# A change to a kernel

A Trainium2 kernel in raw Bass. Each change is traced through the code before it is run; then its result is given, and at the end why.

## The inputs

From the reference program:

~~~python
D_MODEL = 1024
BATCH = 1
SEQ = 512
DEPTH = 1
HGRN_HEADS = 8
HGRN_DK = 128
HGRN_DV = 128
HGRN_WIDTH = HGRN_HEADS * HGRN_DK
HGRN_CHUNK = 64
CONV_CH = D_MODEL // 2
CONV_WIDTH = 31
N_EXPERTS = 16
N_GROUPS = 4
EXPERTS_PER_GROUP = N_EXPERTS // N_GROUPS
TOP_K = 2
EXPERT_FF = 512
IN_COLS = 4 * HGRN_WIDTH + 2 * CONV_CH + 2 * D_MODEL
EPS = 1e-6
kernel_name = "hgrn2_conformer_gated_moe_adaln"
_drawn_inputs = setup_inputs
def setup_inputs(seed: int = 0) -> dict:
    key = jax.random.key(seed)
    ks = jax.random.split(key, 24)
    f32 = jnp.float32
    def nrm(k, shape, scale):
        return jax.random.normal(k, shape, f32) * scale
    H_DV = HGRN_HEADS * HGRN_DV
    return {
        "x": nrm(ks[0], (BATCH, SEQ, D_MODEL), 1.0),
        "c": nrm(ks[1], (BATCH, D_MODEL), 1.0),
        "w_ada": nrm(ks[2], (DEPTH, D_MODEL, 6 * D_MODEL), 0.5 * D_MODEL ** -0.5),
        "b_ada": nrm(ks[3], (DEPTH, 6 * D_MODEL), 0.02),
        "norm_mix_g": 1.0 + nrm(ks[4], (DEPTH, D_MODEL), 0.02),
        "w_in": nrm(ks[5], (DEPTH, D_MODEL, IN_COLS), D_MODEL ** -0.5),
        "hgrn_lb_logits": nrm(ks[6], (DEPTH, HGRN_WIDTH), 0.5),
        "hgrn_onorm_g": 1.0 + nrm(ks[7], (DEPTH, HGRN_HEADS, HGRN_DV), 0.02),
        "w_o_hgrn": nrm(ks[8], (DEPTH, H_DV, D_MODEL), H_DV ** -0.5),
        "conv_w": nrm(ks[9], (DEPTH, CONV_WIDTH, CONV_CH), CONV_WIDTH ** -0.5),
        "conv_b": nrm(ks[10], (DEPTH, CONV_CH), 0.02),
        "conv_ln_g": 1.0 + nrm(ks[11], (DEPTH, CONV_CH), 0.02),
        "conv_ln_b": nrm(ks[12], (DEPTH, CONV_CH), 0.02),
        "w_o_conv": nrm(ks[13], (DEPTH, CONV_CH, D_MODEL), CONV_CH ** -0.5),
        "w_out": nrm(ks[14], (DEPTH, D_MODEL, D_MODEL), D_MODEL ** -0.5),
        "norm_ffn_g": 1.0 + nrm(ks[15], (DEPTH, D_MODEL), 0.02),
        "w_router": nrm(ks[16], (D_MODEL, N_EXPERTS), D_MODEL ** -0.5),
        "router_bias": nrm(ks[17], (N_EXPERTS,), 0.01),
        "w_gate_e": nrm(ks[18], (DEPTH, N_EXPERTS, D_MODEL, EXPERT_FF), D_MODEL ** -0.5),
        "w_up_e": nrm(ks[19], (DEPTH, N_EXPERTS, D_MODEL, EXPERT_FF), D_MODEL ** -0.5),
        "w_down_e": nrm(ks[20], (DEPTH, N_EXPERTS, EXPERT_FF, D_MODEL), EXPERT_FF ** -0.5),
        "final_norm_g": 1.0 + nrm(ks[21], (D_MODEL,), 0.02),
    }
def setup_inputs(seed=0):
    import zlib
    import numpy as np
    out = dict(_drawn_inputs(seed))
    spreads = {}
    factors = {'norm_mix_g': 4.899,
     'hgrn_onorm_g': 22.958,
     'conv_b': 34.136,
     'conv_ln_g': 51.424,
     'conv_ln_b': 64.0,
     'final_norm_g': 7.608,
     'norm_ffn_g': 8.0,
     'router_bias': 8.0}
    for name, (base, spread) in spreads.items():
        noise = np.random.default_rng([zlib.crc32(name.encode()), seed]).standard_normal(out[name].shape)
        drawn = base * np.exp(spread * noise) if base else spread * noise
        out[name] = __import__('jax').numpy.asarray(drawn.astype(out[name].dtype))
    for name, factor in factors.items():
        out[name] = (out[name] * factor).astype(out[name].dtype)
    return out
~~~

## The kernel

This version passes the check below. Parts that the changes do not touch are left out, as marked.

~~~python
from contextlib import ExitStack
import concourse.bass as bass
from concourse import mybir
import numpy as np
F32 = mybir.dt.float32
F32R = mybir.dt.float32r
I32 = mybir.dt.int32
ACT = mybir.ActivationFunctionType
ALU = mybir.AluOpType
AX = mybir.AxisListType
P = 128
T = 512
D = 1024
KT = D // P
TT = T // P
# ... lines 16 to 19 left out
CT = CC // P
CW = 31
PADW = CW - 1
NE = 16
FF = 512
EPS = 1e-6
CHW = 256
NUNIT = QH * TT
NLEV = 7
LANES = 3
GT = 2
JS = P // GT
MAXR = 11
NPOS = LANES * MAXR
# ... lines 34 to 40 left out
C_CW, C_CB, C_LG, C_LB2, C_WR = 48, 48 + CT * CW, 52 + CT * CW, 56 + CT * CW, 60 + CT * CW
C_ALL = C_WR + KT * NE
K_ID, K_ONE, K_MD, K_MC, K_MV, K_TRI, K_IO = 0, 128, 256, 384, 512, 640, 768
K_W4, K_VAL = K_IO + P, K_IO + P + 4
K_ALL = K_VAL + 2 * TT
# ... lines 46 to 58 left out
def trunk_kernel(nc, xT, x, cols, consts, masks, w_ada, b_ada_row, w_in, w_o_hgrn, w_o_conv,
# ... lines 60 to 72 left out
    with ctx:
# ... lines 74 to 80 left out
        def at(name, where, shape, dt=F32, plus=0):
            return nc.alloc_sbuf_tensor_at(name, shape, dt, offset=placed[where] + plus)
# ... lines 83 to 89 left out
        h_hi = at("h_hi", "HT", [P, KT, T], F32R)
        h_lo = at("h_lo", "HT", [P, KT, T], F32R, 16384)
# ... lines 92 to 114 left out
        xt_t = at("xt_t", "ON0", [P, KT, T])
        xsq = at("xsq", "CS", [P, KT, T])
# ... lines 117 to 119 left out
        cact32 = at("cact32", "TMP", [P, KT, 32])
        on_hi = [at("on0_hi", "ON0", [P, QH, T], F32R), at("on1_hi", "Q", [P, QH, T], F32R)]
        on_lo = [at("on0_lo", "ON0", [P, QH, T], F32R, 8192), at("on1_lo", "V", [P, QH, T], F32R)]
        mb_t = [at("mb0", "F", [P, 4, T]), at("mb1", "K", [P, 4, T])]
        m_hi = at("m_hi", "CS", [P, KT, T], F32R)
        m_lo = at("m_lo", "TOT", [P, KT, T], F32R)
        ada_acc = at("ada_acc", "UACC", [P, 4, D])
        ada_p = [at("ada_p0", "DG", [P, 4, T]), at("ada_p1", "ST", [P, 4, T])]
        rows = at("rows", "ON0", [P, 4, D])
        x2_t = at("x2_t", "Q", [P, TT, D])
        h2_t = at("h2_t", "F", [P, TT, D])
        h2T = at("h2T", "TOT", [P, KT, T])
        gffn = at("gffn", "TMP", [P, D])
        cols_t = at("cols_t", "COLS", [P, C_ALL])
        con_t = at("con_t", "CONST", [P, K_ALL])
# ... lines 135 to 141 stand in the diff
        eps_c = at("eps_c", "SMALL", [P, 1], F32, 224)
        nst = at("nst", "SMALL", [P, 8], F32, 256)
        wsel = at("wsel", "SMALL", [P, 2, TT], F32, 288)
        nsq = at("nsq", "SMALL", [P, TT, 4], F32, 448)
        gi = at("gi", "SMALL", [P, 1], I32, 704)
        si = at("si", "SMALL", [P, 1], I32, 736)
        jobs_i = at("jobs_i", "TABLE", [P, NPOS + 1], I32)
        idx_s = at("idx_s", "TABLE", [P, NPOS], I32, TBL)
        idx_g = at("idx_g", "TABLE", [P, NPOS], I32, 2 * TBL)
        part = at("part", "SMALL", [P, 1], F32, 320)
        eps32 = at("eps32", "SMALL", [P, 1], F32, 384)
        ada_s = at("ada_s", "SMALL", [P, 8], F32, 352)
        rb_t = at("rb_t", "SMALL", [P, NE], F32, 768)
        spacer = [at(f"spacer{i}", "SMALL", [P, 1], F32, 832 + 32 * i) for i in range(2)]
        warm = at("warm", "SMALL", [P, 1], F32, 896)
# ... lines 157 to 163 left out
        heT = at("heT", "F", [P, KT // GT, P], F32, 4096)
        sg_t = at("sg_t", "F", [P, FG], F32, 6144)
        a_t = at("a_t", "F", [P, FG], F32, 7168)
        aT = at("aT", "K", [P, 4 // GT, P])
        gfin = at("gfin", "TMP", [P, D])
        fin = [at("fin0", "HT", [P, 2, D]), at("fin1", "HT", [P, 2, D], F32, 8192),
               at("fin2", "HT", [P, 2, D], F32, 16384), at("fin3", "HT", [P, 2, D], F32, 24576)]
# ... lines 171 to 177 stand in the diff
        ha = ctx.enter_context(nc.psum_tensor("ha", [P, 4, 512], F32))
        ident = con_t[:, K_ID:K_ID + P]
        ones = con_t[:, K_ONE:K_ONE + P]
        mean_d = con_t[:, K_MD:K_MD + P]
        mean_c = con_t[:, K_MC:K_MC + P]
        mean_v = con_t[:, K_MV:K_MV + P]
        tri = con_t[:, K_TRI:K_TRI + P]
        sem = lambda name: ctx.enter_context(nc.semaphore(name))
        s_par = sem("params_loaded")
        s_par2 = sem("masks_loaded")
        s_xt = [sem(f"xT_half{i}_loaded") for i in range(2)]
        s_ada = [sem(f"ada_piece{i}_loaded") for i in range(8)]
        s_raw = [sem(f"raw_chunk_loaded{i}") for i in range(2)]
        s_hi = sem("chunk_hi_done")
# ... lines 192 to 260 left out
        s_h2w = sem("h2_written")
        s_h2p = sem("h2_transposed")
        s_h2c = sem("h2T_copied")
        s_lg = sem("logits_done")
        s_sc = sem("router_scores")
# ... lines 266 to 272 stand in the diff
        s_ix = sem("index_table_done")
        s_ig = sem("gather_indices_done")
        s_jb = sem("job_table_done")
        s_er = [[sem(f"expert_lane{s}_chunk{c}_loaded") for c in range(6)] for s in range(LANES)]
        s_gc = sem("gather_index_copied")
        s_g = sem("tokens_gathered")
        s_xp = sem("tokens_transposed")
        s_he = sem("tokens_copied")
# ... lines 281 to 292 left out
        s_sp = [sem(f"spacer{i}_set") for i in range(2)]
# ... lines 294 to 305 left out
        def bank_of(s):
            return ha[:, s - 2, :] if s in (2, 3) else proj[:, s % 2, :]
# ... lines 308 to 376 left out
        def _(sp):
            sp.dma_start(cols_t[:, :], cols).then_inc(s_par, 16)
            sp.dma_start(con_t[:, :], consts).then_inc(s_par, 16)
            xTv = xT.rearrange("(k p) t -> p k t", p=P)
            wa = w_ada[0].rearrange("(k p) n -> p k n", p=P)
            def ada_first(b):
                for h in range(2):
                    i, c0 = 2 * b + h, D * (b % 2) + T * (b // 2)
                    sp.dma_start(ada_w[i][:, :, :], wa[:, 4 * h:4 * h + 4, c0:c0 + T]).then_inc(s_ada[i], 16)
# ... lines 386 to 396 left out
            for n in range(NCH):
# ... lines 398 to 403 left out
                if chunks[n] == ("wo", 1):
                    sp.wait_ge(s_ml, KT)
                    sp.dma_start(gffn[:, :], g_ffn.broadcast_to([P, D])).then_inc(s_gf, 16)
# ... lines 407 to 420 left out
            for c in range(3):
                expert_load(sp, NE - 1, 1, c)
            tile_ready(sp, len(steps) - 1)
            for c in range(3, 6):
                expert_load(sp, NE - 1, 1, c)
# ... lines 426 to 432 stand in the diff
                sp.wait_ge(s_er[2][c], 16)
            sp.wait_ge(s_jb, 1)
            e2 = sp.value_load(jobs_i[0:1, 2 * MAXR:2 * MAXR + 1], min_val=0, max_val=NE - 1)
            with sp.If(e2 == 1):
                for c in range(6):
# ... lines 438 to 441 left out
            last = last_round(sp)
            with sp.Fori(1, last + 1) as r:
                now = [sp.value_load(jobs_i[0:1, bass.ds(r + MAXR * s, 1)], min_val=0, max_val=NE - 1) for s in range(LANES)]
                old = [sp.value_load(jobs_i[0:1, bass.ds(r + (MAXR * s - 1), 1)], min_val=0, max_val=NE - 1) for s in range(LANES)]
                for s, cs in ((0, (0, 1, 2, 3)), (1, (0, 1, 2, 3)), (0, (4, 5)), (2, (0, 1, 2, 3)), (1, (4, 5)), (2, (4, 5))):
                    with sp.If(now[s] == old[s]):
                        for c in cs:
                            sp.wait_ge(s_gt if c < 2 else s_up if c < 4 else s_dn, r * LANES + (s - LANES + 1))
                            expert_load(sp, now[s], s, c, 16)
                    with sp.Else():
                        for c in cs:
                            sp.wait_ge(s_gt if c < 2 else s_up if c < 4 else s_dn, r * LANES + (s - LANES + 1))
                            expert_load(sp, now[s], s, c)
            sp.wait_ge(s_ys, last * (16 * LANES) + (16 * LANES + 16))
# ... lines 456 to 462 left out
        def _(pe):
            def mm3(outap, a_hi, a_lo, b_hi, b_lo, first, last):
                pe.matmul(outap, a_hi, b_hi, start=first, stop=False)
                pe.matmul(outap, a_hi, b_lo, start=False, stop=False)
                return pe.matmul(outap, a_lo, b_hi, start=False, stop=last)
# ... lines 468 to 495 left out
            pe.matmul(pp[:, 0:T], mean_d, xsq[:, 0, :], start=True, stop=True).then_inc(s_p0, 1)
# ... lines 497 to 615 left out
            for s, (kind, tile, n, t) in enumerate(steps):
# ... lines 617 to 623 left out
                if kind in ("iv", "wo"):
                    a_hi, a_lo = (h_hi, h_lo) if kind == "iv" else (m_hi, m_lo)
                    for j in range(2):
                        tk = slice(P * (2 * t + j), P * (2 * t + j) + P)
                        for k in range(KT):
                            if kind == "wo" and tile == 0 and j == 0:
                                pe.wait_ge(s_ml, k + 1)
                            mm = mm3(bank[:, CHW * j:CHW * (j + 1)], a_hi[:, k, tk], a_lo[:, k, tk],
                                     hi[:, k, :], lo[:, k, :], k == 0, k == KT - 1)
                else:
                    kk = CT if kind == "yb" else KT
# ... lines 635 to 658 left out
            def h2_transpose(tt):
# ... lines 660 to 663 left out
                    pe.wait_ge(s_h2c, tt - 1)
                for k in range(KT):
                    mm = pe.transpose(ha[:, 2 * (tt % 2) + k // 4, P * (k % 4):P * (k % 4) + P],
                                      h2_t[:, tt, P * k:P * k + P], ident)
# ... lines 668 to 677 stand in the diff
            h2_transpose(2)
# ... lines 679 to 708 stand in the diff
            def ff_half(r, s, c, out_ps):
                pe.wait_ge(s_er[s][c], r * 16 + (32 if s == 2 else 16))
                w = expert_view(s, c)
                for k in range(4):
                    kb = 4 * (c % 2) + k
                    j_, c_ = kb // (KT // GT), kb % (KT // GT)
                    for i in range(GT):
                        mm = pe.matmul(out_ps[JS * i:JS * i + JS, 0:FG], heT[:, c_, JS * j_:JS * j_ + JS],
                                       w[:, k, FG * i:FG * i + FG], start=(kb == 0), stop=(kb == KT - 1))
                return mm
            def gate(j, r, s, first=False):
                pe.wait_ge(s_he, j + 1)
                if not first:
                    pe.wait_ge(s_sg, j)
                ff_half(r, s, 0, proj[:, 0, :])
                ff_half(r, s, 1, proj[:, 0, :]).then_inc(s_gt, 1)
            def up(j, r, s, first=False):
                if not first:
                    pe.wait_ge(s_a, j)
                ff_half(r, s, 2, proj[:, 1, :])
                ff_half(r, s, 3, proj[:, 1, :]).then_inc(s_up, 1)
            def act_t(j, first=False):
                pe.wait_ge(s_a, j + 1)
                if not first:
                    pe.wait_ge(s_at, j)
                for c in range(4 // GT):
                    mm = pe.transpose(ha[:, 0, P * c:P * c + P], a_t[:, P * c:P * c + P], ident)
                mm.then_inc(s_ad, 1)
            def down(j, r, s, first=False):
                pe.wait_ge(s_at, j + 1)
                if not first:
                    pe.wait_ge(s_y, j)
                for c in (4, 5):
                    pe.wait_ge(s_er[s][c], r * 16 + (32 if s == 2 else 16))
                    w = expert_view(s, c)
                    for k in range(2):
                        fb = 2 * (c - 4) + k
                        i_, c_ = fb // (4 // GT), fb % (4 // GT)
                        for i in range(GT):
                            mm = pe.matmul(ha[JS * i:JS * i + JS, 1, 0:DG_], aT[:, c_, JS * i_:JS * i_ + JS],
                                           w[:, k, DG_ * i:DG_ * i + DG_], start=(fb == 0), stop=(fb == 3))
                mm.then_inc(s_dn, 1)
            def lane(j, r, s, back, first=False, second=False):
                gate(j, r, s, first)
                if not first:
                    act_t(j - 1, second)
                up(j, r, s, first)
# ... lines 756 to 762 stand in the diff
            with pe.Fori(1, last + 1) as r:
                for s in range(LANES):
                    lane(r * LANES + s, r, s, r if s else r - 1)
            act_t(last * LANES + (LANES - 1))
            down(last * LANES + (LANES - 1), last, LANES - 1)
# ... lines 768 to 770 left out
        def _(act):
            act.wait_ge(s_par, 16 * 2)
            act.activation(cact[:, :], cols_t[:, C_C:C_C + 8], ACT.Sigmoid).then_inc(s_cs, 1)
            for k in range(KT):
# ... lines 775 to 800 left out
            act.activation(rst[:, :], pp[:, 0:T], ACT.Sqrt, bias=eps_c[:, 0:1]).then_inc(s_sq0, 1)
            load_table(ACT.Sigmoid, 1)
# ... lines 803 to 814 left out
            def evacuate(s, kind, tile, n, t):
                bank = bank_of(s)
                if kind == "cb":
                    tile_ready(act, s)
                    act.activation(acc[:, tile, :], bank, ACT.Sigmoid).then_inc(s_free[s % 2], 1)
                elif kind == "fz":
# ... lines 821 to 825 left out
                    act.activation(f_t[:, tile % QH, :], bank, ACT.Sigmoid).then_inc(s_free[s % 2], 1)
                elif kind in ("iv", "og"):
# ... lines 828 to 831 left out
                    act.activation(tmp[:, tmp_no[s] % 2, :], bank, ACT.Sigmoid).then_inc(s_sig, 1)
                elif kind == "gb":
# ... lines 834 to 840 left out
                    act.activation(mb_t[tile // 4][:, tile % 4, :], bank, ACT.Sigmoid).then_inc(s_free[s % 2], 1)
                elif kind == "ga":
# ... lines 843 to 847 left out
                    act.activation(tmp[:, tmp_no[s] % 2, :], bank, ACT.Sigmoid).then_inc(s_free[s % 2], 1)
# ... lines 849 to 871 left out
            def ada_load(g):
# ... lines 873 to 877 left out
                col = 2 * D + T * (g // 2)
                act.dma_start(ada_p[g % 2][:, :, :], wa[:, 4 * (g % 2):4 * (g % 2) + 4, col:col + T]).then_inc(s_ap[g % 2], 16)
            def item(what):
# ... lines 881 to 894 left out
                elif what == ("ln", 1):
                    act.wait_ge(s_l1, 2)
                    act.wait_ge(s_hl, KT)
                    act.activation(rst[:, :], pp[:, 512:1024], ACT.Sqrt, bias=eps_c[:, 0:1]).then_inc(s_la, 1)
                elif what == ("ln", 2):
                    for ct in range(CT):
                        act.wait_ge(s_ld, 3 + ct)
                        act.activation(usq[:, ct, :], acc[:, ct, :], ACT.Sigmoid,
                                       scale=cols_t[:, C_LG + ct:C_LG + ct + 1],
                                       bias=cols_t[:, C_LB2 + ct:C_LB2 + ct + 1]).then_inc(s_la, 1)
# ... lines 905 to 928 left out
            act.activation(nst[:, 4:8], nst[:, 0:4], ACT.Sqrt, scale=1.0 / D, bias=eps_c[:, 0:1]).then_inc(s_xs, 1)
            load_table(ACT.Sigmoid, 3)
            def h2T_copy(tt):
                act.wait_ge(s_h2p, tt + 1)
                act.activation(h2T[:, :, P * tt:P * tt + P],
                               ha[:, 2 * (tt % 2):2 * (tt % 2) + 2, :].rearrange("p a (k n) -> p (a k) n", n=P),
                               ACT.Copy).then_inc(s_h2c, 1)
            for tt in range(TT):
                act.wait_ge(s_h2, tt + 1)
                act.dma_start(h2_dram[P * tt:P * (tt + 1), :], h2_t[:, tt, :]).then_inc(s_h2w, 16)
# ... lines 939 to 946 stand in the diff
                if not first:
                    act.wait_ge(s_a, j)
                act.activation(sg_t[:, :], proj[:, 0, 0:FG], ACT.Silu).then_inc(s_sg, 1)
            def tokens_out(j, first=False):
                act.wait_ge(s_xp, j + 1)
# ... lines 952 to 957 stand in the diff
                silu(s, s == 0)
                tokens_out(s + 1)
            last = last_round(act)
            with act.Fori(1, last + 1) as r:
                for s in range(LANES):
                    silu(r * LANES + s)
                    tokens_out(r * LANES + (s + 1))
            load_table(ACT.Sqrt, 5)
            for tt in range(TT):
# ... lines 967 to 969 left out
                act.activation(fsq[:, :], fin[tt][:, 1, :], ACT.Square, accum_out=nst[:, tt:tt + 1]).then_inc(s_fa, 1)
                act.wait_ge(s_fa, 2 * tt + 1)
                act.activation(nst[:, 4 + tt:5 + tt], nst[:, tt:tt + 1], ACT.Sqrt, scale=1.0 / D,
                               bias=eps_c[:, 0:1]).then_inc(s_fa, 1)
        @block.vector
        def _(dve):
# ... lines 976 to 978 left out
            for i in range(GT):
                dve.memset(part[JS * i:JS * i + JS, :], float(i - GT)).then_inc(s_pt, 1)
            dve.wait_ge(s_par, 16 * 2)
            dve.tensor_tensor(lbc[:, 0:8], cols_t[:, C_LB:C_LB + 8], cols_t[:, C_LB:C_LB + 8],
# ... lines 983 to 986 left out
            dve.tensor_tensor(lbc[:, 0:8], lbc[:, 8:16], lbc[:, 8:16], ALU.subtract).then_inc(s_lb, 1)
            dve.wait_ge(s_lb, 3)
            dve.tensor_scalar(lbc[:, 8:16], lbc[:, 0:8], -1.0, 1.0, ALU.mult, ALU.add).then_inc(s_lb, 1)
            dve.wait_ge(s_cs, 1)
# ... lines 991 to 996 stand in the diff
                if n:
                    dve.wait_ge(s_lo, n)
                dve.tensor_tensor(w_lo[:, n % 2, :], w_raw[:, n % 2, :], w_hi[:, n % 2, :].bitcast(F32),
                                  ALU.subtract).then_inc(s_lo, 1)
# ... lines 1001 to 1011 left out
            dve.reciprocal(rst[:, :], rst[:, :]).then_inc(s_rdone, 1)
            def mod_columns(g):
                dve.wait_ge(s_acp, 2 * g + 2)
                dve.tensor_reduce(ada_s[:, :], pp[:, :].rearrange("p (q j r) -> p q j r", j=4, r=32)[:, :, :, 0], AX.X,
                                  ALU.add).then_inc(s_as, 1)
                dve.wait_ge(s_as, g + 1)
                dve.tensor_tensor(mod1[:, :].rearrange("p (a k) -> p a k", a=2)[:, :, 4 * g:4 * g + 4],
                                  ada_s[:, :].rearrange("p (a k) -> p a k", a=2),
                                  cols_t[:, C_BADA:C_BADA + 16].rearrange("p (a k) -> p a k", a=2)[:, :, 4 * g:4 * g + 4],
                                  ALU.add).then_inc(s_md, 1)
                dve.wait_ge(s_md, 2 * g + 1)
                dve.scalar_tensor_tensor(mod1[:, 8 + 4 * g:12 + 4 * g], mod1[:, 8 + 4 * g:12 + 4 * g], 1.0,
                                         cols_t[:, C_GMIX + 4 * g:C_GMIX + 4 * g + 4],
# ... lines 1025 to 1053 left out
            def evacuate(s, kind, tile, n, t):
# ... lines 1055 to 1076 left out
                elif kind == "iv":
# ... lines 1078 to 1080 left out
                    c0 = CHW * ((tile // 2) % 2)
# ... lines 1082 to 1106 left out
                elif kind == "wo":
# ... lines 1108 to 1113 left out
                    c0 = CHW * (tile // 2)
                    r2 = rst[:, :].rearrange("p (a n) -> p a n", a=2)
                    dve.tensor_tensor(r2, bank.rearrange("p (a n) -> p a n", a=2),
                                      rows[:, 0:1, c0:c0 + CHW].broadcast_to([P, 2, CHW]), ALU.mult).then_inc(free, 1)
# ... lines 1118 to 1120 left out
                    if tile == 3:
# ... lines 1122 to 1126 left out
                        dve.wait_ge(s_mp, KT)
# ... lines 1128 to 1150 left out
            def item(what):
# ... lines 1152 to 1159 left out
                elif what[0] == "lev":
# ... lines 1161 to 1168 left out
                    dve.copy_predicated(dst, msk.broadcast_to([P, NUNIT, 64 // m, m]),
                                        pp[:, :].rearrange("p (u b m) -> p u b m", u=NUNIT, m=m)).then_inc(s_st, 1)
# ... lines 1171 to 1177 left out
                    dve.tensor_tensor(qv, qv, tv.broadcast_to([P, 1024 // m, m]), ALU.mult).then_inc(s_qu, 1)
                elif what[0] == "x2":
# ... lines 1180 to 1182 left out
                    for c in (1, 2):
                        dec = tot[NLEV][:, :].rearrange("p (h c) -> p h c", c=TT)[:, :, c:c + 1]
                        dve.wait_ge(s_ss, 5 * qd + 2 * c - 1)
                        dve.tensor_tensor(ss_t[:, c, :].rearrange("p (h n) -> p h n", h=QH),
                                          ss_t[:, c - 1, :].rearrange("p (h n) -> p h n", h=QH),
                                          dec.broadcast_to([P, QH, DK]), ALU.mult).then_inc(s_ss, 1)
                        dve.wait_ge(s_ss, 5 * qd + 2 * c)
                        dve.tensor_tensor(ss_t[:, c, :], ss_t[:, c, :], ha[:, c, :], ALU.add).then_inc(s_ss, 1)
                elif what[0] == "x4":
                    dve.wait_ge(s_rt, what[1] + 1)
                    dve.reciprocal(osq[:, 0, :], osq[:, 0, :]).then_inc(s_ri, 1)
# ... lines 1194 to 1198 left out
                elif what == ("ln", 1):
                    dve.wait_ge(s_la, 2)
                    dve.reciprocal(rst[:, :], rst[:, :]).then_inc(s_ld, 1)
# ... lines 1202 to 1204 left out
                elif what == ("ln", 2):
                    for ct in range(CT):
                        dve.wait_ge(s_la, 3 + ct)
                        dve.tensor_scalar(acc[:, ct, :], acc[:, ct, :], cols_t[:, C_LG + ct:C_LG + ct + 1],
                                          cols_t[:, C_LB2 + ct:C_LB2 + ct + 1], ALU.mult, ALU.add).then_inc(s_ld, 1)
# ... lines 1210 to 1226 left out
            def ada_half(g):
                col = T * (g // 2)
# ... lines 1229 to 1260 left out
            dve.tensor_reduce(nst[:, 0:4], nsq[:, :, :], AX.X, ALU.add).then_inc(s_nr, 1)
            dve.wait_ge(s_xs, 4 * TT + 1)
            dve.reciprocal(nst[:, 4:8], nst[:, 4:8]).then_inc(s_n2, 1)
            dve.wait_ge(s_n2, 2)
            dve.wait_ge(s_xg, 8)
            for tt in range(TT):
                dve.scalar_tensor_tensor(h2_t[:, tt, :], h2_t[:, tt, :], nst[:, 4 + tt:5 + tt], rows[:, 1, :],
                                         ALU.mult, ALU.add).then_inc(s_h2, 1)
            n_r = [0]
            def go(ins):
                n_r[0] += 1
                ins.then_inc(s_r, 1)
            def settle():
                dve.wait_ge(s_r, n_r[0])
            def r(i, a=0, b=TT * NE):
                return rt[:, i, a:b]
            def four(ap):
                return ap.rearrange("p (g e) -> p g e", e=4)
            def col(ap):
                return ap.rearrange("p (g o) -> p g o", o=1)
            def tt_(o, a, b, op):
                go(dve.tensor_tensor(o, a, b, op))
            def by_tt(ap):
                return ap.rearrange("p (a e) -> p a e", a=TT)
# ... lines 1285 to 1295 stand in the diff
            mx, mn = r(2, 0, 32), r(2, 32, 64)
            tt_(col(mx), pairs[:, :, 0:1], pairs[:, :, 1:2], ALU.max)
            tt_(col(mn), pairs[:, :, 0:1], pairs[:, :, 1:2], ALU.min)
            settle()
            top_, low, mid, second = [r(3, 16 * a, 16 * a + 16) for a in range(4)]
            halves = lambda ap, i: ap.rearrange("p (g two) -> p g two", two=2)[:, :, i:i + 1]
            tt_(col(top_), halves(mx, 0), halves(mx, 1), ALU.max)
            tt_(col(low), halves(mx, 0), halves(mx, 1), ALU.min)
            tt_(col(mid), halves(mn, 0), halves(mn, 1), ALU.max)
            settle()
            tt_(second, low, mid, ALU.max)
            tt_(four(r(6)), v, col(top_).broadcast_to([P, 16, 4]), ALU.is_equal)
            settle()
            gs, geq, geqw, gone = [r(4, 16 * a, 16 * a + 16) for a in range(4)]
            tt_(gs, top_, second, ALU.add)
            tt_(four(r(7)), four(r(6)), w4.broadcast_to([P, 16, 4]), ALU.mult)
            tt_(four(r(9)), v, col(second).broadcast_to([P, 16, 4]), ALU.is_equal)
            settle()
            largest(r(5, 0, 4), four(gs))
            largest(r(5, 16, 32), four(r(7)))
            settle()
            tt_(four(geq), four(gs), col(r(5, 0, 4)).broadcast_to([P, 4, 4]), ALU.is_equal)
            tt_(four(r(8)), four(r(7)), col(r(5, 16, 32)).broadcast_to([P, 16, 4]), ALU.is_equal)
            settle()
            tt_(four(geqw), four(geq), w4.broadcast_to([P, 4, 4]), ALU.mult)
            tt_(r(10), r(9), r(8), ALU.is_gt)
            settle()
            largest(r(5, 4, 8), four(geqw))
            tt_(four(r(11)), four(r(10)), w4.broadcast_to([P, 16, 4]), ALU.mult)
            settle()
            tt_(four(gone), four(geqw), col(r(5, 4, 8)).broadcast_to([P, 4, 4]), ALU.is_equal)
            largest(r(5, 32, 48), four(r(11)))
            settle()
            tt_(four(r(12)), four(r(11)), col(r(5, 32, 48)).broadcast_to([P, 16, 4]), ALU.is_equal)
            gsel = col(gone).broadcast_to([P, 16, 4])
            tt_(four(r(13)), four(r(8)), gsel, ALU.mult)
            settle()
# ... lines 1333 to 1359 stand in the diff
            settle()
            go(dve.tensor_scalar(nb, nb, 1.0 / JS, ROUND, ALU.mult, ALU.add))
            go(dve.tensor_scalar(div, div, ROUND, None, ALU.add))
            settle()
            go(dve.tensor_scalar(nb, nb, -ROUND, None, ALU.add))
            go(dve.tensor_scalar(div, div, -ROUND, None, ALU.add))
            settle()
# ... lines 1367 to 1373 stand in the diff
            ids = rt[:, 28, 0:NPOS]
            ide = rt[:, 29, 0:NPOS]
            off_ = rt[:, 30, 0:MAXR]
            skip = rt[:, 31, 0:MAXR]
            lane_ = lambda ap, s: ap[:, MAXR * s:MAXR * (s + 1)]
            tt_(start, incl, nb, ALU.subtract)
            tt_(rt[:, 25:27, :], twice(slot), rt[:, 13:15, :], ALU.mult)
            go(dve.scalar_tensor_tensor(off_, steps_r, 3.0, njobs.broadcast_to([P, MAXR]), ALU.mult, ALU.is_lt))
            go(dve.tensor_scalar(behind, njobs, -1.0, None, ALU.add))
            settle()
            start_b = start.rearrange("p (o e) -> p o e", o=1)
            tt_(by_tt(job), by_tt(div), start_b.broadcast_to([P, TT, NE]), ALU.add)
            go(dve.tensor_reduce(r(18, 0, 8), rt[:, 25:27, :].rearrange("p c (a e) -> p (c a) e", e=NE), AX.X, ALU.add))
            go(dve.tensor_reduce(n_rounds, off_, AX.X, ALU.add))
            go(dve.scalar_tensor_tensor(lane_(ids, 1), steps_r, -1.0, behind.broadcast_to([P, MAXR]), ALU.mult, ALU.add))
            settle()
# ... lines 1390 to 1400 stand in the diff
            go(dve.scalar_tensor_tensor(off_, steps_r, 1.0, third.broadcast_to([P, MAXR]), ALU.mult, ALU.is_ge))
            go(dve.tensor_scalar(skip, steps_r, first, third, ALU.is_ge, ALU.mult))
            settle()
            tt_(lane_(ide, 2), lane_(ids, 2), off_, ALU.subtract)
            tt_(lane_(ids, 0), steps_r, skip, ALU.add)
            settle()
            go(dve.scalar_tensor_tensor(lane_(ids, 2), off_, 64.0, lane_(ids, 2), ALU.mult, ALU.add))
            go(dve.tensor_copy(ide[:, 0:2 * MAXR], ids[:, 0:2 * MAXR]))
            settle()
# ... lines 1410 to 1417 stand in the diff
            go(dve.tensor_reduce(rt[:, 12, 0:NPOS], ge, AX.X, ALU.add))
            settle()
            go(dve.tensor_scalar(jobs_i[:, 0:NPOS], rt[:, 12, 0:NPOS], -1.0, None, ALU.add))
# ... lines 1421 to 1426 stand in the diff
            go(dve.scalar_tensor_tensor(rt[:, 11, 0:NPOS], table, float(GT), part[:, 0:1].broadcast_to([P, NPOS]),
                                        ALU.mult, ALU.add))
            settle()
            tt_(idx_s[:, :], rt[:, 10, 0:NPOS], rt[:, 11, 0:NPOS], ALU.add)
            settle()
            dve.tensor_single_scalar(idx_g[:, :], idx_s[:, :], GT * T - 1, ALU.bitwise_and).then_inc(s_ig, 1)
            for i in range(1, GT):
                tk = slice(JS * i, JS * i + JS)
                go(dve.tensor_copy(rows[tk, 3, 0:DG_], rows[tk, 3, DG_ * i:DG_ * i + DG_]))
            settle()
            def product(j, first=False):
                dve.wait_ge(s_sg, j + 1)
                dve.wait_ge(s_up, j + 1)
                if not first:
                    dve.wait_ge(s_ad, j)
                dve.tensor_tensor(a_t[:, :], proj[:, 1, 0:FG], sg_t[:, :], ALU.mult).then_inc(s_a, 1)
            def act_out(j, first=False):
                dve.wait_ge(s_ad, j + 1)
                if not first:
# ... lines 1446 to 1451 left out
            def lane(j, first=False, second=False):
                if not first:
                    act_out(j - 1, second)
                product(j, first)
                if not first:
                    y_out(j - 1)
            for s in range(LANES):
                lane(s, s == 0, s == 1)
            last = last_round(dve)
            with dve.Fori(1, last + 1) as rr:
                for s in range(LANES):
                    lane(rr * LANES + s)
            act_out(last * LANES + (LANES - 1))
            y_out(last * LANES + (LANES - 1))
            dve.wait_ge(s_gl, 16)
            for tt in range(TT + 1):
                if tt < TT:
                    dve.wait_ge(s_fl[tt], 16)
                    dve.scalar_tensor_tensor(fin[tt][:, 0, :], fin[tt][:, 0, :], wsel[:, 0, tt:tt + 1], x2_t[:, tt, :],
# ... lines 1471 to 1474 left out
                if tt:
                    q = tt - 1
                    dve.wait_ge(s_fa, 2 * q + 2)
                    dve.reciprocal(nst[:, 4 + q:5 + q], nst[:, 4 + q:5 + q]).then_inc(s_fr, 1)
# ... lines 1479 to 1483 left out
        def _(pool):
            pool.dma_start(rb_t[:, :], router_bias.broadcast_to([P, NE])).then_inc(s_ys, 16)
# ... lines 1486 to 1502 left out
            for s, (kind, tile, n, t) in enumerate(steps):
# ... lines 1504 to 1513 left out
                for what in SLOT.get(s, ()):
                    if what[0] == "lev" and what[2] > 0:
# ... lines 1516 to 1525 left out
                        pool.tensor_tensor(kv, kv, tv.broadcast_to([P, 1024 // m, m]), ALU.mult).then_inc(s_ku, 1)
# ... lines 1527 to 1529 left out
                    pool.tensor_tensor(o_t[:, h, :], o_t[:, h, :], og_t[:, h, :], ALU.mult).then_inc(s_oo, 1)
                if (1, QH - 1) in O_NORM.get(s, ()):
                    pool.wait_ge(s_cl, CT)
                    pool.memset(ada_acc[:, :, :], 0.0).then_inc(s_az, 1)
# ... lines 1534 to 1545 stand in the diff
            def scatter(j, at_):
                pool.wait_ge(s_ys, j * 16 + 16)
                pool.tensor_copy(si[:, :], idx_s[:, bass.ds(at_, 1)]).then_inc(s_yc, 1)
                pool.wait_ge(s_yc, j + 1)
                pool.wait_ge(s_y, j + 1)
                pool.wait_ge(s_sp[1], j + 1)
                pool.tensor_tensor(spacer[1][:, :], ones[:, 0:1], ones[:, 0:1], ALU.mult).then_inc(s_sp[1], 1)
                pool.indirect_dma_start(y_parts, bass.IndirectOffsetOnAxis(ap=si[:, 0:1], axis=0), y_sb[:, :], None,
                                        bounds_check=GT * NPAIR - 1, oob_is_err=False).then_inc(s_ys, 16)
            for sp_ in range(2):
                pool.tensor_tensor(spacer[sp_][:, :], ones[:, 0:1], ones[:, 0:1], ALU.mult).then_inc(s_sp[sp_], 1)
# ... lines 1557 to 1564 stand in the diff
                    scatter(s - 1, (s - 1) * MAXR)
            last = last_round(pool)
            with pool.Fori(1, last + 1) as r:
                for s in range(LANES):
                    gather(r * LANES + (s + 2), r + ((s + 2) % LANES * MAXR + (s + 2) // LANES))
                    if s:
                        scatter(r * LANES + (s - 1), r + (s - 1) * MAXR)
# ... lines 1572 to 1578 stand in the diff
    a = {k: np.ascontiguousarray(v) for k, v in inputs.items()}
    def per_channel(v):
        return v.reshape(-1, P).T
    cols = np.concatenate([
        per_channel(a["c"]), per_channel(a["b_ada"][0, :2 * D]), per_channel(a["norm_mix_g"]),
# ... lines 1584 to 1586 left out
        a["w_router"].reshape(KT, P, NE).transpose(1, 0, 2).reshape(P, KT * NE)], axis=1)
    one = np.ones((P, P), np.float32)
# ... lines 1589 to 1600 left out
    feed = {
# ... lines 1602 to 1604 left out
        "router_bias": a["router_bias"].reshape(1, NE), "g_ffn": a["norm_ffn_g"].reshape(1, D),
# ... lines 1606 to 1620 left out
~~~

## The check

Each version is built for the chip and then run in the instruction-level simulator with its race detector on. The run must end, and the outputs must be finite and agree with the reference within bounds. A version can fail by a data race, a semaphore race, a deadlock, NaN or inf, wrong values, a read of memory that it has not written, or a refusal by the build. The simulator fills memory that was never written with NaN and refuses most reads of bytes that still belong to an earlier tile. The race detector takes semaphore waits and drains, with what follows from them, as order. Queue order serves between TensorE's matmuls and transposes, except in the row-tile case below; on another engine it does not order a compute instruction's write after an earlier compute instruction's read, whatever the distance. It also counts as data races, when nothing orders them, two engines on one PSUM bank and 32-partition quadrant, reads included; two matmuls from different row tiles of one tiling mode into one bank and quadrant; and two Pool instructions in which different Q7 cores both read or both write the same 16 partitions, the cores being counted from each operand's start partition. A wait on an engine's compute instruction covers its earlier compute instructions. Most reads of SBUF or PSUM bytes last written under another tensor's name are refused, padding included.

## Change 1, to the kernel above

~~~diff
--- before.py
+++ after.py
@@ -135,7 +135,8 @@
         mask_t = at("mask_t", "MASK", [P, NLEV * 64], I32)
         tmp = at("tmp", "TMP", [P, 2, T])
         rst = at("rst", "RST", [P, T])
-        sc_T = at("sc_T", "RST", [NE, T])
+        lgt = at("lgt", "RST", [P, T])
+        sel = at("sel", "SMALL", [P, 3, NE], F32, 512)
         mod1 = at("mod1", "SMALL", [P, 16])
         cact = at("cact", "SMALL", [P, 8], F32, 64)
         lbc = at("lbc", "SMALL", [P, 32], F32, 96)
@@ -171,7 +172,8 @@
         fsq = at("fsq", "ST", [P, D])
         fsq2 = at("fsq2", "ST", [P, D], F32, 4096)
         rt = at("rt", "ON0", [P, 32, TT * NE])
-        slot1 = at("slot1", "ON0", [P, 2 * TT, P], F32, 8192)
+        slot1 = at("slot1", "ON0", [P, 2 * TT, JS], F32, 8192)
+        place0 = at("place0", "ON0", [P, TT, JS], F32, 8192 + 8 * TT * JS)
         job1 = at("job1", "MASK", [P, 2 * TT, NPOS])
         proj = ctx.enter_context(nc.psum_tensor("proj", [P, 2, 512], F32))
         pp = ctx.enter_context(nc.psum_tensor("pp", [P, 1024], F32))
@@ -266,7 +268,11 @@
         s_r = sem("routing_steps")
         s_dv = sem("choices_done")
         s_rk = sem("ranks_done")
-        s_sT = sem("router_scores_transposed")
+        s_sT = sem("logits_transposed")
+        s_sl = sem("partial_sum_selector")
+        s_lc = sem("partial_logits_copied")
+        s_cu = sem("choices_summed")
+        s_p1 = sem("first_job_places")
         s_pt = sem("part_numbers_set")
         s_oh1 = sem("places_one_hot")
         s_oj = sem("jobs_one_hot")
@@ -426,7 +432,7 @@
             sp.wait_ge(s_xs, 4 * TT)
             for c in range(4):
                 expert_load(sp, 1, 2, c)
-            sp.wait_ge(s_lg, 1)
+            sp.wait_ge(s_lg, TT)
             for c in (4, 5):
                 expert_load(sp, 1, 2, c)
             for c in range(6):
@@ -668,10 +674,13 @@
                 mm.then_inc(s_h2p, 1)
             def logits(tt):
                 pe.wait_ge(s_h2c, tt + 1)
-                for k in range(KT):
-                    mm = pe.matmul(pp[0:NE, P * tt:P * tt + P], cols_t[:, C_WR + NE * k:C_WR + NE * k + NE],
-                                   h2T[:, k, P * tt:P * tt + P], start=(k == 0), stop=(k == KT - 1))
-                return mm
+                for h in range(2):
+                    for j in range(4):
+                        kb = 4 * h + j
+                        c0 = C_WR + NE * (kb if j < 3 else kb - 1)
+                        mm = pe.matmul(pp[32 * j:32 * j + 32, P * tt:P * tt + P], cols_t[:, c0:c0 + 32],
+                                       h2T[:, kb, P * tt:P * tt + P], start=(h == 0), stop=(h == 1))
+                mm.then_inc(s_lg, 1)
             h2_transpose(0)
             h2_transpose(1)
             logits(0)
@@ -679,30 +688,35 @@
             logits(1)
             h2_transpose(3)
             logits(2)
-            logits(3).then_inc(s_lg, 1)
-            pe.wait_ge(s_sc, 1)
+            logits(3)
+            pe.wait_ge(s_sl, 3)
             for tt in range(TT):
-                mm = pe.transpose(pp[:, 512 + NE * tt:512 + NE * tt + NE], sc_T[:, P * tt:P * tt + P], ident[0:NE, 0:NE])
+                pe.wait_ge(s_lc, tt + 1)
+                mm = pe.matmul(pp[:, 512 + NE * tt:512 + NE * tt + NE], lgt[:, P * tt:P * tt + P], sel[:, 2, :],
+                               start=True, stop=True)
             mm.then_inc(s_sT, 1)
             pe.wait_ge(s_dv, 1)
-            chosen = rt[:, 20, :]
-            pe.matmul(pp[:, 576:640], tri, chosen, start=True, stop=False)
-            for t2 in range(TT - 1):
-                for tt in range(t2 + 1, TT):
-                    pe.matmul(pp[:, 576 + NE * tt:576 + NE * tt + NE], ones, chosen[:, NE * t2:NE * t2 + NE],
-                              start=False, stop=(t2 == TT - 2))
-            pe.matmul(pp[:, 640:704], ones, chosen, start=True, stop=True).then_inc(s_rk, 1)
-            pe.wait_ge(s_oh1, 2 * TT)
+            pe.matmul(pp[:, 576:640], tri, rt[:, 20, :], start=True, stop=False)
+            pe.wait_ge(s_cu, 2)
+            pe.matmul(pp[:, 592:640], ones, rt[:, 25, 0:48], start=False, stop=True)
+            pe.matmul(pp[:, 640:656], ones, rt[:, 25, 48:64], start=True, stop=True).then_inc(s_rk, 1)
+            pe.wait_ge(s_p1, 1)
+            for kb in range(KT):
+                q = P * (kb % (KT // GT)) + JS * (kb // (KT // GT))
+                for tt in range(TT):
+                    mm = pe.matmul(pp[:, q:q + JS], h2_t[:, tt, P * kb:P * kb + P], place0[:, tt, :],
+                                   start=(tt == 0), stop=(tt == TT - 1))
+            mm.then_inc(s_xp, 1)
+            pe.wait_ge(s_oh1, 1)
             pe.wait_ge(s_oj, 1)
             for c in range(2 * TT):
-                mm = pe.matmul(pp[:, 704:704 + NPOS], slot1[:, c, :], job1[:, c, :], start=(c == 0), stop=(c == 2 * TT - 1))
+                for i in range(GT):
+                    mm = pe.matmul(pp[JS * i:JS * i + JS, 704:704 + NPOS], slot1[:, c, :], job1[:, c, :],
+                                   start=(c == 0), stop=(c == 2 * TT - 1))
             mm.then_inc(s_ix, 1)
-            def tokens(j, first=False):
-                pe.wait_ge(s_g, j * 16 + 16)
-                if first:
-                    pe.wait_ge(s_ig, 1)
-                else:
-                    pe.wait_ge(s_he, j)
+            def tokens(j):
+                pe.wait_ge(s_g, j * 16)
+                pe.wait_ge(s_he, j)
                 for c in range(KT // GT):
                     mm = pe.transpose(pp[:, P * c:P * c + P], xg[:, P * c:P * c + P], ident)
                 mm.then_inc(s_xp, 1)
@@ -756,7 +770,6 @@
                 tokens(j + 1)
                 if not first:
                     down(j - 1, back, (s - 1) % LANES, second)
-            tokens(0, True)
             for s in range(LANES):
                 lane(s, 0, s, 0, s == 0, s == 1)
             last = last_round(pe)
@@ -939,8 +952,8 @@
                 h2T_copy(tt)
             act.wait_ge(s_n2, 1)
             act.dma_start(gfin[:, :], g_final.broadcast_to([P, D])).then_inc(s_gl, 16)
-            act.wait_ge(s_lg, 1)
-            act.activation(sc_T[:, :], pp[0:NE, 0:T], ACT.Sigmoid).then_inc(s_sc, 1)
+            act.wait_ge(s_sT, 1)
+            act.activation(rt[:, 0, :], pp[:, 512:576], ACT.Sigmoid).then_inc(s_sc, 1)
             load_table(ACT.Silu, 4)
             def silu(j, first=False):
                 act.wait_ge(s_gt, j + 1)
@@ -952,6 +965,7 @@
                 if not first:
                     act.wait_ge(s_up, j)
                 act.activation(heT[:, :, :].rearrange("p c n -> p (c n)"), pp[:, 0:DG_], ACT.Copy).then_inc(s_he, 1)
+            act.wait_ge(s_h2w, 16 * TT)
             tokens_out(0, True)
             act.wait_ge(s_jb, 1)
             for s in range(LANES):
@@ -991,6 +1005,10 @@
             dve.tensor_tensor(cact[:, :], cact[:, :], cols_t[:, C_C:C_C + 8], ALU.mult).then_inc(s_ca, 1)
             dve.wait_ge(s_ca, 1)
             dve.tensor_copy(cact32[:, :, :], cact[:, :].rearrange("p (k o) -> p k o", o=1).broadcast_to([P, KT, 32])).then_inc(s_c32, 1)
+            dve.tensor_tensor(sel[:, 0, :], ident[:, 0:16], ident[:, 32:48], ALU.add).then_inc(s_sl, 1)
+            dve.tensor_tensor(sel[:, 1, :], ident[:, 64:80], ident[:, 112:128], ALU.add).then_inc(s_sl, 1)
+            dve.wait_ge(s_sl, 2)
+            dve.tensor_tensor(sel[:, 2, :], sel[:, 0, :], sel[:, 1, :], ALU.add).then_inc(s_sl, 1)
             def split_lo(n):
                 dve.wait_ge(s_hi, n + 1)
                 raw_ready(dve, n)
@@ -1285,11 +1303,13 @@
             def largest(o, src):
                 go(dve.tensor_reduce(o, src, AX.X, ALU.max))
             w4 = con_t[:, K_W4:K_W4 + 4].rearrange("p (o e) -> p o e", o=1)
+            for tt in range(TT):
+                dve.wait_ge(s_lg, tt + 1)
+                dve.tensor_copy(lgt[:, P * tt:P * tt + P], pp[:, P * tt:P * tt + P]).then_inc(s_lc, 1)
+            go(dve.memset(r(19, 0, 16), 0.0))
             dve.wait_ge(s_ys, 16)
-            dve.wait_ge(s_sT, 1)
-            scores = pp[:, 512:512 + TT * NE]
-            tt_(by_tt(r(1)), by_tt(scores), rb_t[:, :].rearrange("p (o e) -> p o e", o=1).broadcast_to([P, TT, NE]), ALU.add)
-            go(dve.tensor_copy(r(0), scores))
+            dve.wait_ge(s_sc, 1)
+            tt_(by_tt(r(1)), by_tt(r(0)), rb_t[:, :].rearrange("p (o e) -> p o e", o=1).broadcast_to([P, TT, NE]), ALU.add)
             settle()
             v = four(r(1))
             pairs = r(1).rearrange("p (g two) -> p g two", two=2)
@@ -1333,27 +1353,26 @@
             tt_(four(r(14)), four(r(12)), gsel, ALU.mult)
             settle()
             dve.tensor_tensor(r(20), r(13), r(14), ALU.add).then_inc(s_dv, 1)
-            both = rt[:, 13:15, :].rearrange("p c (a e) -> p (c a) e", e=NE)
             twice = lambda ap: ap.rearrange("p (o n) -> p o n", o=1).broadcast_to([P, 2, TT * NE])
-            tt_(rt[:, 15:17, :], twice(r(0)), rt[:, 13:15, :], ALU.mult)
-            go(dve.memset(r(19, 0, 16), 0.0))
-            settle()
-            go(dve.tensor_reduce(wsel[:, :, :].rearrange("p a b -> p (a b)"),
-                                 rt[:, 15:17, :].rearrange("p c (a e) -> p (c a) e", e=NE), AX.X, ALU.add))
-            settle()
-            tt_(r(5, 48, 52), wsel[:, 0, :], wsel[:, 1, :], ALU.add)
-            settle()
-            go(dve.reciprocal(r(5, 52, 56), r(5, 48, 52)))
-            settle()
-            tt_(wsel[:, 0, :], wsel[:, 0, :], r(5, 52, 56), ALU.mult)
-            tt_(wsel[:, 1, :], wsel[:, 1, :], r(5, 52, 56), ALU.mult)
+            chosen = r(20)
+            dve.wait_ge(s_dv, 1)
+            tt_(r(25, 16, 32), chosen[:, 0:16], chosen[:, 16:32], ALU.add)
+            tt_(r(26, 0, 16), chosen[:, 32:48], chosen[:, 48:64], ALU.add)
+            go(dve.tensor_copy(r(25, 0, 16), chosen[:, 0:16]))
+            settle()
+            dve.tensor_tensor(r(25, 32, 48), r(25, 16, 32), chosen[:, 32:48], ALU.add).then_inc(s_cu, 1)
+            dve.tensor_tensor(r(25, 48, 64), r(25, 16, 32), r(26, 0, 16), ALU.add).then_inc(s_cu, 1)
             dve.wait_ge(s_pt, GT)
             dve.wait_ge(s_rk, 1)
-            rank, div, slot, job = r(21), r(22), r(23), r(24)
-            cnt, nb, incl, start = [r(17, 16 * a, 16 * a + 16) for a in range(4)]
-            go(dve.tensor_reduce(cnt, pp[:, 640:704].rearrange("p (a e) -> p e a", a=TT), AX.X, ALU.add))
-            go(dve.tensor_copy(rank, pp[:, 576:640]))
-            settle()
+            rank, cnt = pp[:, 576:640], pp[:, 640:656]
+            div, slot, job = r(22), r(23), r(24)
+            nb, incl, start = [r(17, 16 * a, 16 * a + 16) for a in range(1, 4)]
+            io = con_t[:, K_IO:K_IO + P]
+            key = r(21, 0, TT)
+            go(dve.scalar_tensor_tensor(col(key), by_tt(chosen)[:, :, 0:1], -1024.0, by_tt(rank)[:, :, 0:1], ALU.mult, ALU.add))
+            settle()
+            dve.scalar_tensor_tensor(place0[:, :, :], io[:, 0:JS].rearrange("p (o s) -> p o s", o=1).broadcast_to([P, TT, JS]),
+                                     -1024.0, col(key).broadcast_to([P, TT, JS]), ALU.add, ALU.is_equal).then_inc(s_p1, 1)
             half_job = JS / 2 - 0.5
             go(dve.tensor_scalar(nb, cnt, 1.0, half_job, ALU.max, ALU.add))
             go(dve.tensor_scalar(div, rank, -half_job, 1.0 / JS, ALU.add, ALU.mult))
@@ -1367,7 +1386,6 @@
             go(dve.tensor_tensor_scan(incl, nb, r(19, 0, 16), 0.0, ALU.add, ALU.add))
             go(dve.scalar_tensor_tensor(slot, div, float(-JS), rank, ALU.mult, ALU.add))
             settle()
-            io = con_t[:, K_IO:K_IO + P]
             steps_r = io[:, 0:MAXR]
             njobs = incl[:, NE - 1:NE]
             n_rounds, behind, third, first = [r(27, a, a + 1) for a in range(4)]
@@ -1390,11 +1408,8 @@
             tt_(rt[:, 15:17, :], twice(job), rt[:, 13:15, :], ALU.mult)
             go(dve.scalar_tensor_tensor(third, n_rounds, -2.0, njobs, ALU.mult, ALU.add))
             tt_(first, n_rounds, start[:, 1:2], ALU.min)
-            for c in range(2 * TT):
-                dve.tensor_scalar(slot1[:, c, :].rearrange("p (g s) -> p g s", g=GT),
-                                  io[:, 0:JS].rearrange("p (o s) -> p o s", o=1).broadcast_to([P, GT, JS]),
-                                  r(18, c, c + 1), con_t[:, K_VAL + c:K_VAL + c + 1],
-                                  ALU.is_equal, ALU.mult).then_inc(s_oh1, 1)
+            dve.tensor_tensor(slot1[:, :, :], io[:, 0:JS].rearrange("p (o s) -> p o s", o=1).broadcast_to([P, 2 * TT, JS]),
+                              col(r(18, 0, 8)).broadcast_to([P, 2 * TT, JS]), ALU.is_equal).then_inc(s_oh1, 1)
             settle()
             go(dve.tensor_reduce(r(18, 8, 16), rt[:, 15:17, :].rearrange("p c (a e) -> p (c a) e", e=NE), AX.X, ALU.add))
             go(dve.tensor_scalar(lane_(ids, 2), steps_r, first, None, ALU.add))
@@ -1410,8 +1425,9 @@
             tt_(job1[:, :, :], ids.rearrange("p (o j) -> p o j", o=1).broadcast_to([P, 2 * TT, NPOS]),
                 col(r(18, 8, 16)).broadcast_to([P, 2 * TT, NPOS]), ALU.is_equal)
             settle()
-            dve.memset(nst[:, 0:1], 0.0).then_inc(s_oj, 1)
-            ge = rt[:, 0:12, :].rearrange("p a b -> p (a b)")[:, 0:NPOS * NE].rearrange("p (j e) -> p j e", e=NE)
+            dve.tensor_tensor(job1[:, :, :], job1[:, :, :], col(con_t[:, K_VAL:K_VAL + 2 * TT]).broadcast_to([P, 2 * TT, NPOS]),
+                              ALU.mult).then_inc(s_oj, 1)
+            ge = rt[:, 2:12, :].rearrange("p a b -> p (a b)")[:, 0:NPOS * NE].rearrange("p (j e) -> p j e", e=NE)
             tt_(ge, ide.rearrange("p (j o) -> p j o", o=1).broadcast_to([P, NPOS, NE]),
                 start_b.broadcast_to([P, NPOS, NE]), ALU.is_ge)
             settle()
@@ -1421,6 +1437,17 @@
             go(dve.tensor_scalar(jobs_i[:, NPOS:NPOS + 1], n_rounds, -1.0, None, ALU.add))
             settle()
             dve.memset(nst[:, 1:2], 0.0).then_inc(s_jb, 1)
+            tt_(rt[:, 15:17, :], twice(r(0)), rt[:, 13:15, :], ALU.mult)
+            settle()
+            go(dve.tensor_reduce(wsel[:, :, :].rearrange("p a b -> p (a b)"),
+                                 rt[:, 15:17, :].rearrange("p c (a e) -> p (c a) e", e=NE), AX.X, ALU.add))
+            settle()
+            tt_(r(18, 16, 20), wsel[:, 0, :], wsel[:, 1, :], ALU.add)
+            settle()
+            go(dve.reciprocal(r(18, 20, 24), r(18, 16, 20)))
+            settle()
+            tt_(wsel[:, 0, :], wsel[:, 0, :], r(18, 20, 24), ALU.mult)
+            tt_(wsel[:, 1, :], wsel[:, 1, :], r(18, 20, 24), ALU.mult)
             dve.wait_ge(s_ix, 1)
             table = pp[:, 704:704 + NPOS]
             go(dve.tensor_scalar(rt[:, 10, 0:NPOS], table, 0.0, float(PADIDX), ALU.is_equal, ALU.mult))
@@ -1534,12 +1561,12 @@
             h2_parts = h2_dram.rearrange("t (j n) -> (t j) n", j=GT)
             y_parts = y_dram.rearrange("t (j n) -> (t j) n", j=GT)
             def gather(j, at_, first=False):
+                pool.wait_ge(s_xp, j)
                 if not first:
-                    pool.wait_ge(s_xp, j)
-                    pool.wait_ge(s_g, j * 16)
+                    pool.wait_ge(s_g, j * 16 - 16)
                 pool.tensor_copy(gi[:, :], idx_g[:, bass.ds(at_, 1)]).then_inc(s_gc, 1)
-                pool.wait_ge(s_gc, j + 1)
-                pool.wait_ge(s_sp[0], j + 1)
+                pool.wait_ge(s_gc, j)
+                pool.wait_ge(s_sp[0], j)
                 pool.tensor_tensor(spacer[0][:, :], ones[:, 0:1], ones[:, 0:1], ALU.mult).then_inc(s_sp[0], 1)
                 pool.indirect_dma_start(xg[:, :], None, h2_parts,
                                         bass.IndirectOffsetOnAxis(ap=gi[:, 0:1], axis=0)).then_inc(s_g, 16)
@@ -1557,8 +1584,7 @@
             pool.wait_ge(s_h2w, 16 * TT)
             pool.wait_ge(s_h2p, TT)
             pool.wait_ge(s_ig, 1)
-            gather(0, 0, True)
-            gather(1, MAXR)
+            gather(1, MAXR, True)
             for s in range(LANES):
                 gather(s + 2, (s + 2) % LANES * MAXR + (s + 2) // LANES)
                 if s:
@@ -1572,7 +1598,7 @@
                     else:
                         scatter(r * LANES - 1, r + (LANES - 1) * MAXR - 1)
             scatter(last * LANES + (LANES - 1), last + (LANES - 1) * MAXR)
-            pool.wait_ge(s_g, last * (16 * LANES) + (16 * LANES + 32))
+            pool.wait_ge(s_g, last * (16 * LANES) + (16 * LANES + 16))
 def kernel(**inputs):
     import concourse.bacc as _bacc
     from concourse.bass_utils import run_bass_kernel_spmd as _run
~~~

### Trace

**Step 1. The diff, hunk by hunk.**
- Tensors: `sc_T` goes. `lgt` [P,T] comes at RST and `sel` [P,3,16] at SMALL+512. `slot1` shrinks to [P,8,64], and `place0` [P,4,64] is added in ON0.
- Semaphores: `s_sl`, `s_lc`, `s_cu`, `s_p1` are new, and `s_sT` has a new meaning.
- SP: waits `s_lg` at TT instead of 1.
- PE logits: four 32-column tiles on `pp` bank 0, with `s_lg` +1 per tile.
- PE after the logits: selector matmuls, summed-choice matmuls, a first-job matmul from `h2_t` with `place0`, and a split index matmul. `tokens(0, True)` is gone.
- ACT: sigmoid from `pp[:, 512:576]` into `rt[:, 0, :]`, and an `s_h2w` wait before the first `tokens_out`.
- DVE: builds `sel`, copies `lgt` tile by tile, sums `chosen`, reads rank and count in PSUM, writes `place0`, makes `slot1` in one instruction, multiplies `job1` by the values, moves `ge` to rows 2..11, and moves `wsel` after `s_jb`.
- Pool: gather 0 is removed and the counts shift by one.

**Step 2. Space and layout.** `nsq` ends at 448+64=512. `sel` takes 3*16*4=192 bytes, 512..704, and `gi` starts at 704. `rt` is 32*64*4=8192 bytes. `slot1` is 8*64*4=2048, so it ends at 10240, and `8192 + 8 * TT * JS` = 8192+2048 is where `place0` starts. It ends at 11264, below `rows[:, 3]` at 12288, which is still read later. Nothing overlaps.

**Step 3. Logit arithmetic.** For j<3 the 32 columns start at block kb, so the first 16 rows of the quadrant are good. For j=3 they start at kb-1, so rows 112..127 are good. With kb=7, c0 is C_WR+96 and the slice ends at C_WR+128, the end of the table. `sel` adds identity columns 0:16, 32:48, 64:80 and 112:128, matching exactly those rows. h=0 starts and h=1 stops each quadrant. The Trainium skill's PSUM page puts the cleared bits at bank × quadrant, so the four open groups do not disturb each other, and tile tt is finished before tile tt+1 starts. The values hold.

**Step 4. Who touches `pp` bank 0 while logits are produced?** `pp` is [P,1024] F32, so columns 0..511 are one 2 KiB bank and all four tiles lie in it. The PE order is:
- `h2_transpose(0)`, `h2_transpose(1)`, `logits(0)`
- `h2_transpose(2)`, `logits(1)`
- `h2_transpose(3)`, `logits(2)`, `logits(3)`

Each `logits(tt)` has a single wait, `pe.wait_ge(s_h2c, tt + 1)`, and ends with `mm.then_inc(s_lg, 1)`.

The reader is `dve.wait_ge(s_lg, tt + 1)` followed by `dve.tensor_copy(lgt[...], pp[:, P * tt:P * tt + P])`.

First trip, tt=0: the copy may start at `s_lg`=1 and reads columns 0..127 on all partitions. PE's next writes to that bank are those of `logits(1)`, on columns 128..255 and all four quadrants. Is there an edge from the copy to that write?
- `logits(1)` waits `s_h2c`>=2, from ACT's `h2T_copy(1)`, which waits `s_h2p`>=2 and DVE's `s_h2`>=2. Those DVE instructions precede the copy.
- `h2_transpose` waits on `s_h2c` at tt-1. Some of its lines are left out but are unchanged, so they cannot name `s_lc`, a semaphore this change creates.
- The only PE waits on `s_lc` stand after `logits(3)`, in the selector loop.

Is there an edge the other way, from `logits(1)` to copy 0? The copy follows all four `h2_t` instructions on DVE, but `s_h2`=4 does not depend on any logits. `s_lg`>=1 covers `logits(0)` only.

A middle trip, tt=1, has `s_lg`>=2 against the writes of `logits(2)` and `logits(3)`, the same gap. On the last trip `s_lg`>=4 covers everything, so copy 3 is ordered. Before the change the only reader waited for `logits(3)`, so this overlap is new. The PSUM page says that TensorE writing and VectorE reading one bank × quadrant collide even at disjoint columns. This is an unordered pair by the check's own definition.

**Step 5. Could timing hide it?** DVE reaches copy 0 after its fourth `h2_t` instruction. `logits(3)` needs the transpose and the ACT copy of that fourth tile, which take their course after it. The copies and the later logits therefore run in the same period. No semaphore forbids overlap in any case.

**Step 6. Bank 1, and the choices.** The selector matmuls write columns 512..575 after `s_sl`>=3 and `s_lc`>=tt+1. ACT reads after `s_sT`. PE returns to bank 1 only after `s_dv`, which descends from `s_sc`. The triangular matmul opens columns 576..639, and 592..639 accumulate prefix sums: c0, c0+c1, c0+c1+c2. Column block 640..655 gets the total, c0+c1+c2+c3. DVE reads rank and count after `s_rk`, and the index matmul at 704 waits `s_oh1` and `s_oj`, both later than the last rank read. That bank stays ordered.

**Step 7. First job.** The key is rank-1024 when expert 0 is chosen and nonnegative otherwise, and `place0` compares it with io-1024. Slots 0..63 match correctly. q = 128*(kb%4)+64*(kb//4) gives the order in which `ff_half` reads `heT`. Bank 0 is written after `s_p1`, which descends from all the `lgt` copies. ACT writes `heT` over `h2_t` after `s_xp`>=1 and `s_h2w`>=64, so both the PE reads and the stores are finished.

**Step 8. Gathers and moved rows.** gather(1) waits `s_xp`>=1, then `s_gc`>=1, with spacer at 1. gather(2) waits `s_g`>=16. tokens(1) waits `s_g`>=16. Gathers run from 1 to 3*last+4, a total of 48*last+64, and the final wait is 48*last+16*3+16, equal. `ge` needs 33*16=528 of 640 elements and leaves row 0 whole for `wsel`. Rows 13 and 14 survive until the moved block, and the later table work uses rows 10 and 11. `slot1` without the value factor is matched by multiplying `job1` after `settle()`. All of this closes.

**Step 9. Weighing.** The only fault found is that of step 4: copies 0, 1 and 2 of `lgt` read `pp` bank 0 with PE writes of later logit tiles unordered against them. It is met before routing begins, and the numbers would otherwise agree. The forecast is a data race reported on that PSUM bank.

Verdict before the run: it fails with a data race (chance of passing: 8 in 100).

### Result

The version failed with a data race.

~~~text
PsumBankConflict: PSUM bank conflict (core 0): PE WRITE(pp) and the earlier DVE READ(pp) both use PSUM bank 2, partitions 0-31, and nothing orders them: the earlier instruction is DVE instruction #438 and engine PE is only synchronized with DVE instructions through #436.
Prior Instruction I-5726 : DVE TensorCopy wait:S[logits_done]>=1 out=[dt.float32@lgt_110_set:[[512, 128], [1, 128]]] in=[dt.float32@pp_set:[[1024, 128], [1, 128]]]  update:S[partial_logits_copied]++1
Current Instruction I-3626 :  PE Matmult wait:S[h2T_copied]>=2 out=[dt.float32@pp_set+128:[[1024, 32], [1, 128]]] in=[dt.float32@h2T_103_set+128:[[4096, 128], [1, 128]], dt.float32@cols_t_105_set+184:[[312, 128], [1, 32]]] start_tensor_calc=True stop_tensor_calc=False tile_size=(128, 32) tile_position=(0, 0) 
~~~

## Trying a fix

Step 4 found this. The earlier `DVE READ(pp)`, #438, is copy 0 with `S[logits_done]>=1`; the current `PE WRITE(pp)` with `S[h2T_copied]>=2`, output `pp_set+128`, opens `logits(1)`. Every copy must follow `logits(3)`, so one DVE wait orders all later tiles too.

~~~diff
--- before.py
+++ after.py
@@ -1305,5 +1305,5 @@
             w4 = con_t[:, K_W4:K_W4 + 4].rearrange("p (o e) -> p o e", o=1)
             for tt in range(TT):
-                dve.wait_ge(s_lg, tt + 1)
+                dve.wait_ge(s_lg, TT)
                 dve.tensor_copy(lgt[:, P * tt:P * tt + P], pp[:, P * tt:P * tt + P]).then_inc(s_lc, 1)
             go(dve.memset(r(19, 0, 16), 0.0))
~~~

At `s_lg` of 4 all logit matmuls are complete, and PE next writes `pp` bank 0 only after `s_p1`, behind the copies. The selector matmuls use the other bank. No deadlock arises, since the logits need no `s_lc`; the count of 4 matches `TT` increments. The remaining risk is a fault later in the change, such as a buffer lifetime in left-out lines, that this early one hid. The printed orders and counts close. Chance of passing: 84 in 100.

The patched version passed the check.

The run confirms that the wait at `TT` removes the conflict and that no other fault stops this version, which was not run on a chip. It cures the fault, but gives up starting copies between logit tiles. "Every copy must follow `logits(3)`" is too strong: a PE wait on `s_lc` before each later tile would be another place to mend. The change's other hunks were tested only together.

## Why change 1 failed

The deciding rule, from the check and the Trainium skill's PSUM page, is that two engines on one bank and 32-partition quadrant need an order between them, even at disjoint columns. In the earlier kernel one ACT read followed the single `s_lg` increment after `logits(3)`.

A chip would be harmed whenever the two overlap: the page measures error 1004 and mostly wrong read data. This was not run on a chip.

The trace in hindsight. Step 4 decided it, naming the exact pair that the message reports. Step 5 argued likely timing, which the verdict did not need. Step 4 also used the left-out waits of `h2_transpose`, sound because `s_lc` is a new name. The patched version changes only the count of one DVE wait and passes, which agrees with the arithmetic and orders of steps 3 and 6 to 8, though the run tests them only together.

To carry over. When one read after a whole group of matmuls becomes a read per tile, map every tile to its PSUM bank and quadrant. Look for an order between each early read and the later tiles' writes, not just those to the same columns.
